# A change to a kernel

A Trainium2 kernel in Tile. Each change is traced through the code before it is run; then its result is given, and at the end why.

## The inputs

From the reference program:

~~~python
D_MODEL = 1024
BATCH = 1
SEQ = 256
DEPTH = 2
GRID_W = 64
CTX_LEN = 256
N_Q_HEADS = 8
N_KV_HEADS = 2
GQA_GROUP = N_Q_HEADS // N_KV_HEADS
HEAD_DIM = 64
ATTN_W = N_Q_HEADS * HEAD_DIM
KV_W = N_KV_HEADS * HEAD_DIM
ROPE_THETA = 10000.0
Q_BLOCK = 128
ATTN_SCALE = HEAD_DIM ** -0.5
CHUNK = 128
SG_GROUPS = 4
SG_GROUP_W = 128
SG_W = SG_GROUPS * SG_GROUP_W
FT_GROUPS = 4
FT_GROUP_W = 128
FT_W = FT_GROUPS * FT_GROUP_W
N_BRANCH = 3
BRANCH_W = 512
OFF_Q = 0
OFF_K = OFF_Q + ATTN_W
OFF_V = OFF_K + KV_W
OFF_U = OFF_V + KV_W
OFF_SGV = OFF_U + SG_W
OFF_FT = OFF_SGV + SG_W
OFF_GATE = OFF_FT + FT_W
IN_W = OFF_GATE + N_BRANCH * D_MODEL
D_FF = 2816
N_EXPERTS = 8
TOP_K = 2
D_FF_EXPERT = 3584
N_DENSE = (DEPTH + 1) // 2
N_MOE = DEPTH // 2
DEEPNORM_ALPHA = (2 * DEPTH) ** 0.25
DEEPNORM_BETA = (8 * DEPTH) ** -0.25
LN_EPS = 1e-6
RMS_EPS = 1e-6
kernel_name = "hybrid_gated_attn_sgmlp_fourier_moe_dit"
_drawn_inputs = setup_inputs
def setup_inputs(seed: int = 0) -> dict:
    key = jax.random.key(seed)
    ks = jax.random.split(key, 24)
    def nrm(k, shape, scale):
        return jax.random.normal(k, shape, jnp.float32) * scale
    d = D_MODEL
    col_scale = jnp.ones((IN_W,), jnp.float32).at[OFF_V:OFF_V + KV_W].set(DEEPNORM_BETA)
    return {
        'x': nrm(ks[0], (BATCH, SEQ, d), 1.0),
        'c': nrm(ks[1], (BATCH, d), 1.0),
        'ctx': nrm(ks[2], (BATCH, CTX_LEN, d), 1.0),
        'c_ctx': nrm(ks[3], (d,), 1.0),
        'w_mod': nrm(ks[4], (DEPTH, d, 6 * d), d ** -0.5),
        'b_mod': nrm(ks[5], (DEPTH, 6 * d), 0.02),
        'w_in': nrm(ks[6], (DEPTH, d, IN_W), d ** -0.5) * col_scale,
        'q_norm': 1.0 + nrm(ks[7], (DEPTH, HEAD_DIM), 0.02),
        'k_norm': 1.0 + nrm(ks[8], (DEPTH, HEAD_DIM), 0.02),
        'sg_w': nrm(ks[9], (DEPTH, SG_GROUPS, CHUNK, CHUNK), CHUNK ** -0.5),
        'sg_b': 1.0 + nrm(ks[10], (DEPTH, SG_GROUPS, CHUNK), 0.02),
        'w_branch': nrm(ks[11], (DEPTH, N_BRANCH, BRANCH_W, d), BRANCH_W ** -0.5),
        'w_out': nrm(ks[12], (DEPTH, d, d), d ** -0.5 * DEEPNORM_BETA),
        'ln1_g': 1.0 + nrm(ks[13], (DEPTH, d), 0.02),
        'ln1_b': nrm(ks[14], (DEPTH, d), 0.02),
        'ln2_g': 1.0 + nrm(ks[15], (DEPTH, d), 0.02),
        'ln2_b': nrm(ks[16], (DEPTH, d), 0.02),
        'ffn_w_gate': nrm(ks[17], (N_DENSE, d, D_FF), d ** -0.5),
        'ffn_w_up': nrm(ks[18], (N_DENSE, d, D_FF), d ** -0.5 * DEEPNORM_BETA),
        'ffn_w_down': nrm(ks[19], (N_DENSE, D_FF, d), D_FF ** -0.5 * DEEPNORM_BETA),
        'router': nrm(ks[20], (N_MOE, d, N_EXPERTS), d ** -0.5),
        'exp_w_gate': nrm(ks[21], (N_MOE, N_EXPERTS, d, D_FF_EXPERT), d ** -0.5),
        'exp_w_up': nrm(ks[22], (N_MOE, N_EXPERTS, d, D_FF_EXPERT), d ** -0.5 * DEEPNORM_BETA),
        'exp_w_down': nrm(ks[23], (N_MOE, N_EXPERTS, D_FF_EXPERT, d), D_FF_EXPERT ** -0.5 * DEEPNORM_BETA),
    }
def setup_inputs(seed=0):
    import zlib
    import numpy as np
    out = dict(_drawn_inputs(seed))
    spreads = {}
    factors = {'ctx': 8.0, 'b_mod': 3.443, 'q_norm': 38.826, 'k_norm': 38.886, 'sg_b': 24.69}
    for name, (base, spread) in spreads.items():
        noise = np.random.default_rng([zlib.crc32(name.encode()), seed]).standard_normal(out[name].shape)
        drawn = base * np.exp(spread * noise) if base else spread * noise
        out[name] = __import__('jax').numpy.asarray(drawn.astype(out[name].dtype))
    for name, factor in factors.items():
        out[name] = (out[name] * factor).astype(out[name].dtype)
    return out
~~~

## The kernel

This version passes the check below. Parts that the changes do not touch are left out, as marked.

~~~python
from collections import deque
from contextlib import ExitStack, contextmanager
from itertools import islice
import concourse.bass as bass
import concourse.tile as tile
from concourse import mybir
from concourse.bass import ds
F32 = mybir.dt.float32
F32R = mybir.dt.float32r
BF = mybir.dt.bfloat16
I32 = mybir.dt.int32
AF = mybir.ActivationFunctionType
OP = mybir.AluOpType
AX = mybir.AxisListType
D = 1024
T = 256
FF = 2816
FE = 3584
NE = 8
EPS = 1e-6
ALPHA = 4.0 ** 0.25
DEPTH = 2
# ... lines 23 to 30 stand in the diff
)
U_FT, U_SGV, U_U, U_Q, U_KV, U_GATE = 0, 2, 4, 6, 8, 9
MOD_GROUPS = ((0, 2), (1, 3), (4, 5), (6, 8), (7, 9), (10, 11))
class Act:
    def __init__(self, hi=None, lo=None):
        self.h, self.l = hi or [], lo or []
    def parts(self, kt, b):
        i, j = divmod(kt, 4)
        s = slice(b * 128, (b + 1) * 128)
        return self.h[i][:, j, s], self.l[i][:, j, s] if self.l else None
class Joint:
    def __init__(self):
        self.h, self.l = [], []
    def parts(self, kt, b):
        i, j = divmod(kt, 2)
        s = slice(b * 128, (b + 1) * 128)
        return self.h[i][:, j, s], self.l[i][:, j, s]
class Pair:
    def __init__(self, kind):
        self.kind, self.flat, self.aT, self.sums, self.work, self.done = kind, {}, {}, None, {}, 0
        self.shared = self.py = None
        self.small = (False, kind == 'mixed')
class Mixed:
    def __init__(self, first, second):
        self.first, self.second = first, second
    def parts(self, kt, i):
        if i:
            return self.second[:, kt, :], None
        return self.first[:, 0, kt, :], self.first[:, 1, kt, :]
class Side:
    def __init__(self, gen):
        self.gen, self.done, self.result = gen, False, None
    def step(self):
        if not self.done:
            try:
                next(self.gen)
            except StopIteration as e:
                self.done, self.result = True, e.value
def ahead(gen, n):
    q = deque()
    for item in gen:
        q.append(item)
        if len(q) > n:
            yield q.popleft()
    yield from q
def mixer_units(l, s):
    inu = lambda u, n=512: [(('w_inu', l, u + i), n) for i in range(n // 256)]
    one = lambda u: [(('w_inu', l, u), 512)]
    P = one(U_FT) + one(U_SGV) + one(U_FT + 1) + one(U_SGV + 1) + inu(U_U) + inu(U_Q)
    if s == 'L':
        P += inu(U_KV, 256) * 2
    gate = lambda n, hh: inu(U_GATE + (n * 2 + hh) * 2)
    branch = lambda n, hh: [(('w_branchu', l, n, hh), 512)]
    for n in (2, 1):
        for hh in range(2):
            P += gate(n, hh) + branch(n, hh)
    P += gate(0, 0) + gate(0, 1) + branch(0, 0) + branch(0, 1)
    return P + [(('w_outu', l, u), 512) for u in range(4)]
def ffn_units():
    f = lambda a, b, n=512: [(('ffnu', u), n) for u in range(a, b)]
    up = lambda c: f(4 * c, 4 * c + 4) if c < 5 else f(20, 22, 256)
    last = up(5) + f(30, 33, 1024)
    return up(0) + up(0) + up(1) + f(22, 26) + up(2) + up(3) + f(26, 30) + up(4) + last + last
class Net:
    def __init__(self, ctx, tc, I, O):
        self.tc, self.nc, self.I, self.O = tc, tc.nc, I, O
        self.side, self.slow, self.ticks, self.slow_every = deque(), deque(), 0, 3
# ... lines 98 to 104 stand in the diff
        self.xp = pool("xp", bufs=4)
        self.psum = [tc.tile_pool(name=n, bufs=b, space=bass.MemoryType.PSUM)
                     for n, b in (("ps", 4), ("sd", 2), ("pt", 2))]
        self.ps, self.sd, self.pt = (p.__enter__() for p in self.psum)
        self.dram = pool("dr", bufs=1, space=bass.MemoryType.DRAM)
    def t4(self, shape, dt=F32):
        return self.t4p.tile(shape, dt, name="t4", tag="t4")
    def t2(self, shape, dt=F32):
        return self.t2p.tile(shape, dt, name="t2", tag="t2")
    def kt4(self, shape, dt=F32):
        return self.mixc.tile(shape, dt, name="kt4", tag="kt4", bufs=2)
    def g4(self, shape, dt=F32):
        return self.g4p.tile(shape, dt, name="g4", tag="g4")
    def u2(self, shape, dt=F32):
        return self.u2p.tile(shape, dt, name="u2", tag="u2")
    def sm(self, shape, dt=F32):
        return self.smp.tile(shape, dt, name="sm", tag="sm")
    def mmps(self, shape=(128, 512), dt=F32):
        return self.ps.tile(list(shape), dt, name="mm", tag="mm")
    def sdps(self, shape=(128, 512), dt=F32):
        return self.sd.tile(list(shape), dt, name="sd", tag="sd")
    def trps(self, shape=(128, 4, 128), dt=F32):
        return self.pt.tile(list(shape), dt, name="tr", tag="tr")
    def act_tiles(self, act, t4=None):
        t4 = t4 or self.t4
        act.h.append(t4([128, 4, 256], F32R))
        act.l.append(t4([128, 4, 256], F32R))
    def spawn(self, gen, queue=None):
        w = Side(gen)
        (self.side if queue is None else queue).append(w)
        return w
    def spawn_first(self, gen):
        w = Side(gen)
        self.side.appendleft(w)
        return w
    def spawn_slow(self, gen):
        w = Side(gen)
        self.slow.append(w)
        return w
    def need(self, w):
        while not w.done:
            w.step()
        return w.result
    def after(self, works):
        for w in works:
            while not w.done:
                w.step()
                yield
    def tick(self):
        self.ticks += 1
        self.credit = min(self.credit + self.rate, 4.0)
        while self.credit >= 1.0:
            while self.side and self.side[0].done:
                self.side.popleft()
            if not self.side:
                break
            self.side[0].step()
            self.credit -= 1.0
        if self.ticks // self.slow_every != (self.ticks - 1) // self.slow_every:
            while self.slow and self.slow[0].done:
                self.slow.popleft()
            if self.slow:
                self.slow[0].step()
    def split(self, hi, lo, src):
        self.nc.scalar.activation(hi, src, AF.Copy)
        self.nc.vector.tensor_sub(lo, src, hi.bitcast(F32))
    def mm3(self, out, a, w, first, last):
        (ah, al), (wh, wl) = a, w
        mm = self.nc.tensor.matmul
        mm(out, ah, wh, start=first, stop=False)
        mm(out, ah, wl, start=False, stop=False)
        mm(out, al, wh, start=False, stop=last)
    def tr(self, out, src):
        self.nc.tensor.transpose(out, src, self.ident)
# ... lines 179 to 186 left out
                    hi = self.hip.tile([128, a2, n], F32R, name="hi", tag="hi")
# ... lines 188 to 191 left out
        w, o, hi, lo = next(self.stream)
# ... lines 193 to 198 left out
    def linear(self, act, units, n, outs, k0=0, first=True, last=True):
        a = 2048 // n
        nk = a * len(units)
        for u, what in enumerate(units):
            for _ in range(2):
                o, hi, lo = self.half(what)
                for b, out in outs:
                    for j in range(hi.shape[1]):
                        kt = u * a + o + j
                        self.mm3(out, act.parts(k0 + kt, b), (hi[:, j, :], lo[:, j, :]),
                                 first and kt == 0, last and kt == nk - 1)
# ... lines 210 to 253 left out
        nc, I, c = self.nc, self.I, self.const
# ... lines 255 to 279 left out
        nc, I, c = self.nc, self.I, self.mixc
# ... lines 281 to 290 left out
        hi = c.tile([128, 2, 128], F32R, name="dch")
# ... lines 292 to 298 left out
    def layer_consts(self, l):
        nc, I, c = self.nc, self.I, self.mixc
# ... lines 301 to 304 left out
        self.sgb = c.tile([128, 4], F32, name="sgb", bufs=2)
        nc.sync.dma_start(self.sgb, I['sg_bT'][l])
        self.gn, self.tab = {}, {}
        for w in ('q', 'k'):
            g = c.tile([128, 64], F32, name=w + "g", bufs=2)
            nc.sync.dma_start(g, I[w + '_norm'][l].partition_broadcast(128))
            t = c.tile([128, 2, 2, 64], F32, name=w + "tab", bufs=2)
# ... lines 312 to 318 left out
    def g_mod(self, l, g, acc=None, load=None):
        nc, I = self.nc, self.I
# ... lines 321 to 344 left out
        mc = self.const.tile([128, 2, 2, 4], F32, name=f"mc{g}", bufs=2)
# ... lines 346 to 380 left out
    def g_modulate(self, act, tiles, l, s, which, t4=None, kind=None):
# ... lines 382 to 406 left out
        ps = [self.mmps((128, n)) for _ in range(2)]
# ... lines 408 to 434 left out
        ps = self.zcols(l, act, U_KV, 256)
# ... lines 436 to 466 left out
        ps = self.zcols(l, act, U_Q)
# ... lines 468 to 538 left out
        py = None
# ... lines 540 to 552 left out
    def g_sgv(self, gs):
# ... lines 554 to 556 left out
        for b in range(2):
            g = gs[b]
# ... lines 559 to 603 left out
    def g_fourier(self, fh, fl):
# ... lines 605 to 608 left out
        for g in range(0, 6, 2):
            if g < 4:
                p = self.sdps((128, 2, 256))
                for i in range(2):
                    gs = slice((g + i) * 128, (g + i + 1) * 128)
                    for b in range(2):
                        self.mm3(p[:, i, :], (fh[:, b, gs], fl[:, b, gs]), self.dl[b], b == 0, b == 1)
# ... lines 616 to 634 left out
        ps = self.zcols(l, act, U_GATE + (n * 2 + hh) * 2)
# ... lines 636 to 639 left out
    def out_kept(self, aT, ps, w, b, u):
        for o, hi, lo in (k[1:] for k in w if k[0] == u):
            for j in range(2):
                self.mm3(ps[b][u % 2], aT.parts(4 * (u // 2) + o + j, b), (hi[:, j, :], lo[:, j, :]),
# ... lines 644 to 658 left out
    def residual_half(self, x, hh, p, gate, alpha, sums=None):
# ... lines 660 to 662 left out
        nc.vector.tensor_mul(t, p, gate[:, s])
# ... lines 664 to 683 left out
    def mixer(self, l, s, act, kv_c=None, early=None):
        nc, I = self.nc, self.I
        self.rate = (1.9, 1.85, 1.95)[2 * l + (s == 'C')]
        zf, zv = ([self.mmps() for _ in range(2)] for _ in range(2))
        lin = lambda u, z, k: self.linear(act, [('w_inu', l, u + k)], 512, list(enumerate(z)), k0=4 * k,
                                          first=k == 0, last=k == 1)
# ... lines 690 to 704 left out
        gs = []
        for b in range(2):
            g = self.u2([128, 4, 128])
            nc.scalar.activation(g, zv[b].rearrange("p (g d) -> p g d", d=128), AF.Gelu_apprx_tanh)
            gs.append(g)
        sv = self.spawn(self.g_sgv(gs))
        ps = self.zcols(l, act, U_U)
# ... lines 712 to 742 left out
        ps = [[self.mmps() for _ in range(2)] for _ in range(2)]
# ... lines 744 to 749 left out
        for u in range(4):
            if u == 2:
                self.need(tr)
            self.linear(aT, [('w_outu', l, u)], 512, [(b, ps[b][u % 2]) for b in range(2)],
                        k0=4 * (u // 2), first=u < 2, last=u >= 2)
        return [self.finish(s, ps, rows)]
    def ffn(self, sL, sC):
        nc, I = self.nc, self.I
        acts, aT = {'L': self.need(sL)}, Joint()
        def up(c, ss):
# ... lines 760 to 766 left out
            gs = []
            for w in range(2):
# ... lines 769 to 785 left out
                for g, p in enumerate(z):
                    if w == 0:
                        a = self.u2([128, 2, 256])
                        nc.scalar.activation(a, p, AF.Silu)
                        gs.append(a)
                    else:
                        nc.vector.tensor_mul(gs[g], gs[g], p)
            t0 = 2 * (c % 2)
            for g, a in enumerate(gs):
# ... lines 795 to 800 left out
        def down(p):
            for hh in range(2):
                ps = [self.mmps() for _ in range(4)]
                for k in range(2):
                    self.linear(aT, [('ffnu', 22 + 4 * p + 2 * hh + k)], 512, list(enumerate(ps)), k0=4 * k,
                                first=k == 0, last=k == 1)
                for i, s in enumerate('LC'):
                    for b in range(2):
                        self.residual_half(self.x[s][b], hh, ps[2 * i + b], rows[s], ALPHA if p == 0 else 1.0)
            aT.h.clear()
            aT.l.clear()
# ... lines 812 to 818 left out
        down(0)
        up(2, 'LC')
        up(3, 'LC')
        down(1)
# ... lines 823 to 825 left out
        def last(s):
# ... lines 827 to 831 left out
            for k in range(3):
                for _ in range(2):
                    o, hi, lo = self.half(('ffnu', 30 + k))
                    kt = 2 * k + o
                    for b in range(2):
                        for hh in range(2):
                            c = slice(hh * 512, (hh + 1) * 512)
                            self.mm3(ps[b][hh], aT.parts(kt, b + 2 * (s == 'C')), (hi[:, 0, c], lo[:, 0, c]),
# ... lines 840 to 842 left out
        return last
    def moe_consts(self):
        nc, I, c = self.nc, self.I, self.moec
# ... lines 846 to 851 left out
        self.iota = {'whole': it[:, 0:3:2], 'mixed': it[:, 0:2], 'tiny': it[:, 3:5]}
# ... lines 853 to 857 left out
        self.before = ld('before', [128, 2, 8, 8])
# ... lines 859 to 862 left out
    def last_out(self, aT, rows, ps, w):
# ... lines 864 to 909 left out
        last = turn(0, xn0)
        with self.tc.issue_after(last.ins):
# ... lines 912 to 934 left out
        mm = nc.tensor.matmul
# ... lines 936 to 968 left out
        for i, most in ((0, 64.5), (1, 32.5)):
            V.scalar_tensor_tensor(few[:, i, :], p[:, 16:24], most, a[:, 2 * STATIC_PAIRS - 3 + i, :],
                                   op0=OP.is_gt, op1=OP.mult)
        V.tensor_reduce(k[:, 0:1], few.rearrange("p a b -> p (a b)"), op=OP.add, axis=AX.X)
        self.kind = c.tile([128, 1], I32, name="kind")
        V.scalar_tensor_tensor(self.kind, ld[:, 0:1], 2.0, k[:, 0:1], op0=OP.mult, op1=OP.add)
        gid = self.t2([128, 2, 8])
        V.scalar_tensor_tensor(gid, ib[:, None, :].to_broadcast([128, 2, 8]), 128.0,
                               p[:, 0:16].rearrange("p (b e) -> p b e", b=2), op0=OP.mult, op1=OP.add)
        for k in range(2):
            t = self.t2([128, 2, 8])
            V.scalar_tensor_tensor(t, rank, float(k), gid, op0=OP.is_equal, op1=OP.mult)
            V.tensor_reduce(self.gms[:, 0, k, :], t, op=OP.add, axis=AX.X)
        return L, rank, valid
    def choices(self, L, rank, valid, j0):
        nc, c = self.nc, self.moec
        V = nc.vector
        np_ = self.sm([128, 1])
        V.tensor_reduce(np_, valid[:, :, 0], op=OP.add, axis=AX.X)
        V.tensor_scalar_max(self.npairs, np_, float(STATIC_PAIRS))
        ms = self.sm([128, 2, 2])
        for k in range(2):
            t = self.sm([128, 2, 8])
            V.scalar_tensor_tensor(t, rank, float(k), L, op0=OP.is_equal, op1=OP.mult)
            V.tensor_reduce(ms[:, k, :], t, op=OP.add, axis=AX.X)
        d = self.sm([128, 2])
        V.tensor_sub(d, ms[:, 1, :], ms[:, 0, :])
        ex = self.sm([128, 2])
        nc.scalar.activation(ex, d, AF.Exp)
        V.tensor_scalar_add(d, ex, 1.0)
        V.reciprocal(self.gate[:, 0, :], d)
        V.tensor_mul(self.gate[:, 1, :], ex, self.gate[:, 0, :])
        for j in set(range(1, STATIC_PAIRS + 1)) - {j0}:
            V.tensor_scalar_add(self.gms[:, j], self.gms[:, 0], -256.0 * j)
    def long(self, shape, dt):
        if self.nlong == self.longs:
            return self.t4(shape, dt)
        self.nlong += 1
        return self.longp.tile(shape, dt, name="long", tag="long", bufs=self.longs)
    def g_pair_prep(self, gm, t4=None, kind='whole'):
        nc = self.nc
        iota = self.iota[kind]
        G = []
        for b in range(2):
            t = self.t2([128, 2, 128])
            nc.vector.tensor_scalar(t, iota, gm[:, 0, b:b + 1], None, op0=OP.is_equal)
            g = self.gp.tile([128, 256], F32R, name="G", tag="G", bufs=4)
            nc.vector.scalar_tensor_tensor(g.rearrange("p (a t) -> p a t", a=2), iota, gm[:, 1, b:b + 1], t,
                                           op0=OP.is_equal, op1=OP.add)
            G.append(g)
        n = 128 if kind == 'tiny' else 256
        def gathered(kt2):
            p = self.trps([128, 2, n])
            for m in range(2):
                c = slice((2 * kt2 + m) * 128, (2 * kt2 + m + 1) * 128)
                for b in range(2):
                    for i in range(2):
                        nc.tensor.matmul(p[:, m, :], self.xs[b][i][:, c], G[b][:, :n], start=b + i == 0,
                                         stop=b + i == 2)
            return p
        if kind == 'tiny':
            act = self.t4([128, 8, 128])
            for kt2 in range(4):
                self.modulated(act[:, 2 * kt2:2 * kt2 + 2, :], gathered(kt2), 1, 'L', 1, kt2)
                yield
            return act, G
        act = Act()
        yield from self.g_modulate(act, gathered, 1, 'L', 1, t4, kind)
        return act, G
    def g_pair_gates(self, gm, G, tiny=False):
        nc = self.nc
        V = nc.vector
        p = self.trps([128, 2, 256], F32R)
        for i in range(2):
            for b in range(2):
                nc.tensor.transpose(p[:, i, b * 128:(b + 1) * 128], G[b][:, i * 128:(i + 1) * 128], self.identr)
        GT = self.gp.tile([128, 2, 256], F32R, name="GT", tag="GT")
        nc.scalar.activation(GT, p.bitcast(F32), AF.Copy)
        yield
        ge = [self.sm([128, 4]) for _ in range(3)]
        for i in range(3):
            V.tensor_scalar(ge[i], gm.rearrange("p k b -> p (k b)"), 128.0 * i, None, op0=OP.is_ge)
        gc = self.sm([128, 2, 2])
        for i in range(2):
            t = self.sm([128, 4])
            V.tensor_sub(t, ge[i], ge[i + 1])
            V.tensor_mul(t, t, self.gate.rearrange("p k b -> p (k b)"))
            V.tensor_add(gc[:, i, :], t[:, 0:2], t[:, 2:4])
        gs = self.gp.tile([128, 2, 2, 2], F32R, name="gs", tag="gs")
        V.tensor_copy(gs[:, :, :, 0], gc)
        V.tensor_sub(gs[:, :, :, 1], gc, gs[:, :, :, 0].bitcast(F32))
        p = self.trps([128, 2, 2])
        gate = self.gp.tile([128, 2], F32, name="gslot", tag="gslot")
        if tiny:
            for i in range(2):
                for h in range(2):
                    for b in range(2):
                        nc.tensor.matmul(p[:, i, :], G[b][:, h * 128:(h + 1) * 128], gs[:, i, b, :],
                                         start=h + b == 0, stop=h + b == 2)
            for i in range(2):
                s = slice(64 * i, 64 * i + 64)
                V.tensor_reduce(gate[s, 0:1], p[s, i, :], op=OP.add, axis=AX.X)
            yield
            return GT, gate
        for i in range(2):
            for b in range(2):
                nc.tensor.matmul(p[:, i, :], G[b][:, i * 128:(i + 1) * 128], gs[:, i, b, :], start=b == 0, stop=b == 1)
        V.tensor_reduce(gate, p, op=OP.add, axis=AX.X)
        yield
        return GT, gate
    def scatter(self, ys, GT, alpha, b, hh, sums=None):
        p = self.mmps()
        if 'tiny' in ys:
            for k in range(2):
                self.nc.tensor.matmul(p, GT[:, hh, b * 128:(b + 1) * 128], ys['tiny'][k], start=k == 0, stop=k == 1)
        else:
            for i in range(2):
                for k in range(2):
                    self.nc.tensor.matmul(p, GT[:, i, b * 128:(b + 1) * 128], ys[i, hh][k],
                                          start=i + k == 0, stop=i + k == 2)
        self.residual_half(self.x['L'][b], hh, p, self.m5, alpha, sums)
    def g_scatter(self, ys, GT, alpha):
        for hh in range(2):
            for b in range(2):
                self.scatter(ys, GT, alpha, b, hh)
                yield
    def g_final(self, ys, GT, alpha, g, beta):
        nc = self.nc
        sums = [self.sm([128, 2]) for _ in range(2)]
        for hh in range(2):
            for b in range(2):
                self.scatter(ys, GT, alpha, b, hh, sums[b])
            yield
        nm = [self.stats_by_sum(self.x['L'][b], sums[b]) for b in range(2)]
        for b in range(2):
            nmu, r = nm[b]
            y = self.t4([128, 1024])
            for hh in range(2):
                s = slice(hh * 512, (hh + 1) * 512)
                nc.vector.scalar_tensor_tensor(y[:, s], self.x['L'][b][:, s], nmu, g[:, s], op0=OP.add, op1=OP.mult)
            for hh in range(2):
                s = slice(hh * 512, (hh + 1) * 512)
                nc.vector.scalar_tensor_tensor(y[:, s], y[:, s], r, beta[:, s], op0=OP.mult, op1=OP.add)
                nc.sync.dma_start(self.O['out'][0, b * 128:(b + 1) * 128, s], y[:, s])
            yield
    def pair_regs(self, j):
        nc = self.nc
        jj = slice(j, j + 1) if isinstance(j, int) else ds(j, 1)
        ex = [nc.sync.value_load(self.ei[0:1, i, jj], min_val=0, max_val=NE - 1) for i in range(2)]
        return ex, {k: getattr(nc, k).value_load(self.ldb[0:1, jj], min_val=0, max_val=1)
                    for k in ('sync', 'scalar', 'vector')}
    def expert_halves(self, plan, one=None, tiny=()):
        nc = self.nc
        regs = {} if one is None else {0: ([one], None)}
        singles = deque(u for j, u in plan if j == 0) if one is not None else ()
        kept = {}
        def parts(u, rs, rv=None):
            n = 512 if u < 56 else 1024
            hi = self.hip.tile([128, 1024 // n, n], F32R, name="hi", tag="hi")
            lo = self.lop.tile([128, 1024 // n, n], F32R, name="lo", tag="lo")
            hf, lf = (a.rearrange("p a n -> p (a n)") for a in (hi, lo))
            nc.scalar.activation(hf, rs, AF.Copy)
            nc.vector.tensor_sub(lf, rs if rv is None else rv, hf.bitcast(F32))
            return hi, lo
        for j, u in plan:
            key = j if isinstance(j, int) else 'loop'
            if key not in regs:
                regs[key] = self.pair_regs(j)
            ex, ldb = regs[key]
            if one is not None and j == 0:
                if u not in kept:
                    raw = self.rawp.tile([128, 2, 1024], F32, name="rp", tag="rp")
# ... lines 1141 to 1145 left out
                hi, lo = parts(u, kept.pop(u))
# ... lines 1147 to 1149 left out
            raw = self.rawp.tile([128, 2, 1024], F32, name="rp", tag="rp")
            for i in range(2):
                nc.sync.dma_start(raw[:, i, :], self.I['expu'][ds(ex[i], 1), u].squeeze(0),
                                  **({'cond': ldb['sync']} if i and j not in tiny else {}))
            if j in tiny:
                yield from ((i, raw[:, i, :], None) for i in range(2))
                continue
            yield 0, *parts(u, raw[:, 0, :])
            yield 1, *parts(u, *(raw[:, ds(ldb[k], 1), :].squeeze(1) for k in ('scalar', 'vector')))
    def gate_up_one(self, P, c):
        nc = self.nc
        gs = []
        for w in range(2):
# ... lines 1163 to 1175 left out
            for g in range(2):
                if w == 0:
                    t = self.u2([128, 2, 256])
                    nc.scalar.activation(t, z[g], AF.Silu)
                    gs.append(t)
                else:
                    nc.vector.tensor_mul(gs[g], gs[g], z[g])
        P.aT[c] = act = Act()
        self.act_tiles(act)
        def split():
            for g in range(2):
                self.split(act.h[0][:, 2 * g:2 * g + 2, :], act.l[0][:, 2 * g:2 * g + 2, :], gs[g])
# ... lines 1188 to 1190 left out
    def gate_up(self, P, c):
        nc = self.nc
        zs = []
        for w in range(2):
            z = [self.mmps() for _ in range(2)]
            zs.append(z)
            for k in range(0, 8, 2):
                yield
                for i, hi, lo in islice(self.stream, 2):
                    for m in range(2):
                        self.mm3(z[i], P.act.parts(k + m, i), (hi[:, m, :], lo[:, m, :]), k + m == 0, k + m == 7)
                    self.tick()
            if w == 0:
                gs = []
                for i in range(2):
                    t = self.u2([128, 512])
                    nc.scalar.activation(t, z[i], AF.Silu)
                    gs.append(t)
        for i in range(2):
            nc.vector.tensor_mul(gs[i], gs[i], zs[1][i])
        P.flat[c] = self.spawn_first(self.g_turned(gs))
# ... lines 1212 to 1215 left out
    def mm_item(self, P, i, out, x, w, first, last):
        if P.small[i]:
            self.nc.tensor.matmul(out, x[0], w[0], start=first, stop=False)
            self.nc.tensor.matmul(out, x[0], w[1], start=False, stop=last)
        else:
            self.mm3(out, x, w, first, last)
# ... lines 1222 to 1225 left out
    def gate_up_mixed(self, P, c):
        nc = self.nc
        gs = []
        def item(z):
# ... lines 1230 to 1233 left out
            gs.append(t)
        def gate(z):
            yield from item(z)
            nc.scalar.activation(gs[0][0:64], gs[0][0:64], AF.Silu)
        def up(z, a, b):
# ... lines 1239 to 1243 left out
            nc.vector.tensor_mul(gs[0][0:64], gs[0][0:64], gs[1][0:64])
            yield
            p = self.trps([128, 4, 1, 64])
            for k in range(4):
                nc.tensor.transpose(p[:, k, 0, :], gs[0][0:64, k * 128:(k + 1) * 128], self.ident[0:64, 0:64])
            self.split_halves(b, p)
            return a, b
        for w in range(2):
            self.settle(P)
            z = [self.mmps() for _ in range(2)]
            for k in range(0, 8, 2):
                yield
                for i, hi, lo in islice(self.stream, 2):
                    for m in range(2):
                        kt = k + m
                        self.mm_item(P, i, z[i], P.act.parts(kt, i), (hi[:, m, :], lo[:, m, :]), kt == 0, kt == 7)
                    self.tick()
            if w == 0:
                g = self.u2([128, 512])
                nc.scalar.activation(g, z[0], AF.Silu)
                P.flat[c] = self.spawn_first(gate(z[1]))
# ... lines 1265 to 1301 left out
    def down_tiny(self, P, cs):
        if P.py is None:
            P.py = self.mmps()
        for c in cs:
            for k in range(4):
                yield
                if k == 0:
                    self.need(P.flat.pop(c))
                    t = P.aT.pop(c)[:, c % 4]
                h, q = divmod(k, 2)
                raws = [r for _, r, _ in islice(self.stream, 2)]
                for i in range(2):
                    x = t[:, q, 64 * i + 32 * h:64 * i + 32 * h + 32]
                    for hh in range(2):
                        o = 64 * i + 32 * hh
                        self.nc.tensor.matmul(P.py[o:o + 32, :], x, raws[i][:, hh * 512:(hh + 1) * 512],
                                              start=c + k == 0, stop=c + k == 9)
                self.tick()
                self.tick()
        return P.py
    def g_turned(self, gs):
        t = self.t4([128, 4, 256])
        for b in range(2):
            p = self.trps()
            for c in range(4):
                self.tr(p[:, c, :], gs[b][:, c * 128:(c + 1) * 128])
# ... lines 1328 to 1344 left out
    def down(self, P, cs, last=False):
        py = [[self.mmps() for _ in range(2)] for _ in range(2)]
        parts = {}
        def prepare(c):
            parts[c] = self.spawn_first(self.g_parts(P, c) if P.kind in ('whole', 'mixed') else
                                        self.after([P.flat.pop(c)]))
        prepare(cs[0])
        for n, c in enumerate(cs):
            for k in range(4):
                yield
                if k == 0:
                    self.need(parts[c])
                    if n + 1 < len(cs):
                        prepare(cs[n + 1])
                    act = P.aT.pop(c)
                split = last and c == cs[-1] and k >= 2
                if split and k == 3:
                    continue
                units = list(islice(self.stream, 4)) if split else islice(self.stream, 2)
                for hs in ((0,), (1,)) if split else ((0, 1),):
                    for m, (i, hi, lo) in enumerate(units):
                        kt = k + m // 2
                        for hh in hs:
                            s = slice(hh * 512, (hh + 1) * 512)
                            x, w = act.parts(kt, i), (hi[:, 0, s], lo[:, 0, s])
                            first, end = n == 0 and kt == 0, c == cs[-1] and kt == 3
                            self.mm_item(P, i, py[i][hh], x, w, first, end)
                        self.tick()
        return py
    def partial(self, P, py):
        nc = self.nc
        if P.kind == 'tiny':
            return
        first = P.sums is None
        if first:
            P.sums = [self.t4([128, 1024]) for _ in range(2)]
        for i in range(2):
            for hh in range(2):
                s = P.sums[i][:, hh * 512:(hh + 1) * 512]
                if first:
                    nc.scalar.activation(s, py[i][hh], AF.Copy)
                else:
                    nc.vector.tensor_add(s, s, py[i][hh])
    def weighed(self, P, py):
        nc = self.nc
        GT, gate = self.need(P.gates)
        if P.kind == 'tiny':
            y = self.t4([128, 2, 512], F32R)
            nc.scalar.activation(y[:, 0, :], py, AF.Copy, scale=gate[:, 0:1])
            nc.vector.scalar_tensor_tensor(y[:, 1, :], py, gate[:, 0:1], y[:, 0, :].bitcast(F32),
                                           op0=OP.mult, op1=OP.subtract)
            return {'tiny': (y[:, 0, :], y[:, 1, :])}, GT
        if P.sums is not None:
            self.partial(P, py)
        ys = {}
        for hh in range(2):
            for i in range(2):
                y = self.t4([128, 2, 512], F32R)
                yh, yl = y[:, 0, :], y[:, 1, :]
                v = py[i][hh] if P.sums is None else P.sums[i][:, hh * 512:(hh + 1) * 512]
                nc.scalar.activation(yh, v, AF.Copy, scale=gate[:, i:i + 1])
                nc.vector.scalar_tensor_tensor(yl, v, gate[:, i:i + 1], yh.bitcast(F32),
                                               op0=OP.mult, op1=OP.subtract)
                ys[i, hh] = (yh, yl)
        return ys, GT
    def start_pair(self, prep, gm, kind='whole'):
        P = Pair(kind)
        P.act, G = self.need(prep)
        P.gates = self.spawn(self.g_pair_gates(gm, G, kind == 'tiny'))
        return P
    def moe(self, logits):
        nc, c = self.nc, self.moec
        gms = self.gms
        routed = self.route(logits)
        self.npairs = c.tile([128, 1], I32, name="npairs")
        self.gate = c.tile([128, 2, 2], F32, name="gate")
        self.m5 = c.tile([128, 1024], F32, name="m5")
        first = nc.sync.value_load(self.ei[0:1, 0, 0:1], min_val=0, max_val=NE - 1)
        for p in reversed(self.psum):
# ... lines 1424 to 1434 stand in the diff
                    self.experts(routed, SCHEDULE[2])
        g = c.tile([128, 2, 2], F32, name="gidv")
        nc.vector.tensor_copy(g, gms[:, STATIC_PAIRS])
        n = nc.values_load(self.npairs[0:1, 0:1], min_val=STATIC_PAIRS, max_val=MAX_PAIRS)
        with self.weight_pools(5, 4, 0), self.tc.For_i(STATIC_PAIRS, n) as it:
            self.stream = ahead(self.expert_halves([(it, u) for u in range(84)]), 2)
            P = self.start_pair(self.spawn(self.g_pair_prep(g)), g)
            for x in range(7):
                deque(self.gate_up(P, x), 0)
            rows = [self.row(self.I[r][1]) for r in ('ln2_g', 'ln2_b')]
            ys, GT = self.weighed(P, self.need(Side(self.down(P, list(range(7)), True))))
            self.need(self.spawn(self.g_final(ys, GT, 1.0, *rows)))
            nc.vector.tensor_scalar_add(g, g, -256.0)
    @contextmanager
    def weight_pools(self, raw, split, long):
        with ExitStack() as ctx:
            pool = lambda name, bufs: ctx.enter_context(self.tc.tile_pool(name=name, bufs=bufs))
            self.rawp, self.hip, self.lop = pool("rawp", raw), pool("whi", split), pool("wlo", split)
            self.ps, self.pt = (ctx.enter_context(self.tc.tile_pool(name=n, bufs=b, space=bass.MemoryType.PSUM))
                                for n, b in (("ps", 6), ("pt", 2)))
            self.tight = False
            self.longp, self.nlong, self.longs = pool("long", 1) if long else None, 0, long
            yield
    def experts(self, routed, schedule, one=None, small=False):
        nc, gms = self.nc, self.gms
        kinds = {0: 'whole' if one is None else 'one'}
        if small:
            kinds.update({STATIC_PAIRS - 2: 'mixed', STATIC_PAIRS - 1: 'tiny'})
        work = {'whole': self.gate_up, 'one': self.gate_up_one, 'mixed': self.gate_up_mixed, 'tiny': self.gate_up_tiny}
        def prep(j):
            kind = kinds.get(j, 'whole')
            return self.g_pair_prep(gms[:, j], None if j else self.long, 'whole' if kind == 'one' else kind)
        order = [[('abcd'.index(w[0]), w[1], [int(x) for x in w[2:]]) for w in t.split('+')]
                 for t in schedule.split()]
        j0 = order[0][0][0]
        if j0:
            nc.vector.tensor_scalar_add(gms[:, j0], gms[:, 0], -256.0 * j0)
        preps = {j0: Side(prep(j0))}
        self.need(preps[j0])
        self.choices(*routed, j0)
        def m5():
            self.gate_row(1, 1, 'L', self.m5)
            yield
        self.slow.append(Side(m5()))
        self.rate = 1.0
        span = {'u': (0, 8), 'g': (0, 4), 'h': (4, 8)}
        def units(j, w, cs):
            return [56 + 4 * c + k for c in cs for k in range(4)] if w == 'd' else \
                [8 * c + k for c in cs for k in range(*span[w])]
        def merged(parts):
            us = [units(*p) for p in parts]
            return [(i, u) for _, i, u in sorted(((k + 0.5) / len(v), i, u) for i, v in enumerate(us)
                                                 for k, u in enumerate(v))]
        def up(P, w, cs):
            for c in cs:
                if c not in P.work:
                    P.work[c] = work[P.kind](P, c)
                    next(P.work[c])
                for _ in range(*span[w]):
                    yield
                    next(P.work[c], None)
            if w in 'uh' and cs[-1] == 6:
                P.act = P.shared = None
        steps = [t for t in order if t[0][1] != 'p']
        self.stream = ahead(self.expert_halves([(t[i][0], u) for t in steps for i, u in merged(t)], one,
                                               [j for j in kinds if kinds[j] == 'tiny']), 2)
        pairs, sc, alpha = {}, None, ALPHA
        for n, parts in enumerate(order):
            if parts[0][1] == 'p':
                preps[parts[0][0]] = self.spawn(prep(parts[0][0]))
                continue
            last = n == len(order) - 1
            rows = [self.row(self.I[r][1]) for r in ('ln2_g', 'ln2_b')] if last else None
            gens = []
            self.tight = len(parts) > 1 and any(p[1] == 'd' for p in parts)
            for j, w, cs in parts:
                if j not in pairs:
# ... lines 1512 to 1518 stand in the diff
                j, w, cs = parts[i]
                try:
                    next(gens[i])
                    continue
                except StopIteration as e:
                    py = e.value
                if w != 'd':
                    continue
                P = pairs[j]
                P.done += len(cs)
                if P.done < 7:
                    self.partial(P, py)
                    continue
                ys, GT = self.weighed(P, py)
                sc = self.spawn(self.g_final(ys, GT, alpha, *rows) if last else self.g_scatter(ys, GT, alpha))
                alpha = 1.0
                del pairs[j], P
        self.need(sc)
        for w in list(self.side) + list(self.slow):
            self.need(w)
        self.side.clear()
        self.slow.clear()
    def run(self, upto=99):
        tc = self.tc
        self.mc, self.gd = {}, {}
        rawpool = tc.tile_pool(name="raw", bufs=4)
        g4pool = tc.tile_pool(name="g4", bufs=2)
        mixpool = tc.tile_pool(name="mixc", bufs=1)
        hipool = tc.tile_pool(name="whi", bufs=4)
        lopool = tc.tile_pool(name="wlo", bufs=4)
        pools = (hipool, lopool, rawpool, g4pool, mixpool)
        self.hip, self.lop, self.rawp, self.g4p, self.mixc = (p.__enter__() for p in pools)
        self.setup()
        self.stream = ahead(self.halves(mixer_units(0, 'L') + mixer_units(0, 'C') + ffn_units() +
                                        mixer_units(1, 'L')), 2)
        self.load_x('L')
        self.mod_bias()
        nL = Side(self.g_norm(self.x['L']))
        self.need(nL)
        xT = []
        for kt2 in range(4):
            t = self.t2([128, 2, 256])
            self.nc.scalar.activation(t, self.x_turned(nL.result, kt2), AF.Copy)
            xT.append(t)
        self.need(Side(self.g_mod(0, 0)))
        hL = Act()
        mL = Side(self.g_modulate(hL, lambda k: xT[k], 0, 'L', 0))
        for _ in range(2):
            mL.step()
        def load(src):
            w = [self.t4([128, 2, 512]) for _ in range(2)]
            for i in range(2):
                self.nc.sync.dma_start(w[i].rearrange("p a n -> p (a n)"), src[:, i * 1024:(i + 1) * 1024])
            return w
        modB = Side(self.g_mod(0, 1, self.sdps, load))
        calls = []
        def early():
            calls.append(1)
            if len(calls) == 1:
                modB.step()
                modB.step()
                def rest():
                    self.need(modB)
                    yield
                    self.need(mL)
                self.side.append(Side(rest()))
            elif len(calls) == 2:
                self.need(modB)
                self.need(mL)
            else:
                self.load_x('C')
                self.mix_consts()
                self.layer_consts(0)
                calls.append(self.modulate([], 0, 'C', 0))
# ... lines 1593 to 1603 left out
        last = self.ffn(sL, sC)
        wL = last('L')
# ... lines 1606 to 1608 left out
        wC = last('C')
# ... lines 1610 to 1617 left out
        with ExitStack() as ctx:
            pool = lambda name, bufs: ctx.enter_context(tc.tile_pool(name=name, bufs=bufs))
            self.moec = pool("moec", 1)
            self.gp = pool("gp", 2)
# ... lines 1622 to 1627 left out
def host_arrays(inputs):
# ... lines 1629 to 1702 left out
    tiny = np.full((2, 2, 2, 32), -1e6, f)
    for h in range(2):
        tiny[h, :, h] = t[:, 0, :32]
    out['iota'] = np.tile(np.concatenate([it, tiny.reshape(2, 128)])[None], (128, 1, 1))
# ... lines 1707 to 1716 left out
    I = {k: nc.dram_tensor("in_" + k, a.shape, mybir.dt.from_np(a.dtype), kind="ExternalInput").ap()
         for k, a in arrays.items()}
# ... lines 1719 to 1724 left out
~~~

## The check

Each version is built for the chip and then run in the instruction-level simulator with its race detector on. The run must end, and the outputs must be finite and agree with the reference within bounds. A version can fail by a data race, a semaphore race, a deadlock, NaN or inf, wrong values, a read of memory that it has not written, or a refusal by the build. The simulator fills memory that was never written with NaN and refuses most reads of bytes that still belong to an earlier tile. Tile gives a tile its slot at its first write; tiles of one tag take their slots in the order in which the code first writes them, while other ready work may be reordered; a deadlock over slots is found when the kernel is built. The race detector takes semaphore waits and drains, with what follows from them, as order. Queue order serves between TensorE's matmuls and transposes, except in the row-tile case below; on another engine it does not order a compute instruction's write after an earlier compute instruction's read, whatever the distance. It also counts as data races, when nothing orders them, two engines on one PSUM bank and 32-partition quadrant, reads included; two matmuls from different row tiles of one tiling mode into one bank and quadrant; and two Pool instructions in which different Q7 cores both read or both write the same 16 partitions, the cores being counted from each operand's start partition. A wait on an engine's compute instruction covers its earlier compute instructions. Most reads of SBUF or PSUM bytes last written under another tensor's name are refused, padding included.

## Change 1, to the kernel above

~~~diff
--- before.py
+++ after.py
@@ -23,8 +23,8 @@
 STATIC_PAIRS = 4
 MAX_PAIRS = 6
 SCHEDULE = (
-    'bu0123456 cp ap bd0123456 cu01+au0 cu23+au1 cu4 cu56+ad01 dp cd0123456+au2 du0123+au34 du456+ad234 '
-    'dd0123+au56 dd45+ad56 dd6',
+    'bu01 dp bu23456+du0 cp ap bd0123456+du1 cu0123456+au0 cd0123456+au1 du2+ad01 du34+au2 du56+au34 '
+    'dd0123+ad234 dd4+au56 dd5+ad56 dd6',
     'au0 bp au1 bu012 ad01 bu345 au2 bu6 cp bd0123456 au3 cu01 ad23 cu234 au4 cu56 dp cd0123456 au5 du0 '
     'ad45 du123 au6 du45 ad6 du6 dd0123456',
     'au0123456 bp ad0123456 bu0123456 cp bd0123456 cu0123456 dp cd0123456 du0123456 dd0123456',
@@ -98,7 +98,7 @@
         self.rate, self.credit = 1.0, 0.0
         pool = lambda name, **k: ctx.enter_context(tc.tile_pool(name=name, **k))
         self.const = pool("const", bufs=1)
-        self.t4p = pool("t4", bufs=18)
+        self.t4p = pool("t4", bufs=20)
         self.t2p = pool("t2", bufs=7)
         self.u2p = pool("u2", bufs=4)
         self.smp = pool("sm", bufs=16)
@@ -1424,11 +1424,11 @@
             p.__exit__(None, None, None)
         kind = nc.values_load(self.kind[0:1, 0:1], min_val=0, max_val=3)
         with self.tc.If(kind < 1) as cmp:
-            with self.tc.block(schedule_with_timeline_sim=True), self.weight_pools(5, 5, 0):
+            with self.tc.block(schedule_with_timeline_sim=True), self.weight_pools(5, 4, 0):
                 self.experts(routed, SCHEDULE[0], first, True)
         with cmp.Else():
             with self.tc.If(kind < 2) as cmp2:
-                with self.tc.block(schedule_with_timeline_sim=True), self.weight_pools(5, 4, 3):
+                with self.tc.block(schedule_with_timeline_sim=True), self.weight_pools(5, 4, 1):
                     self.experts(routed, SCHEDULE[1], first)
             with cmp2.Else():
                 with self.tc.block(schedule_with_timeline_sim=True), self.weight_pools(5, 4, 0):
@@ -1512,7 +1512,7 @@
                     pairs[j] = self.start_pair(preps.pop(j), gms[:, j], kinds.get(j, 'whole'))
                 tiny = pairs[j].kind == 'tiny'
                 g = up(pairs[j], w, cs) if w != 'd' else \
-                    self.down_tiny(pairs[j], cs) if tiny else self.down(pairs[j], cs, last)
+                    self.down_tiny(pairs[j], cs) if tiny else self.down(pairs[j], cs, last and len(parts) == 1)
                 next(g)
                 gens.append(g)
             for i, _ in merged(parts):
~~~

### Trace

1. Hunks in order.
   - `SCHEDULE[0]`: reorders pairs a–d. d's prep and first up chunks move forward. It touches the order of first writes for tags `tr`, `mm`, `G`, `GT`, `gs`, `gslot`, `t4`.
   - `t4` pool: 18 to 20 slots, 4096 bytes each per partition.
   - Kind 0: `weight_pools(5, 5, 0)` to `(5, 4, 0)`, `whi` and `wlo` losing one 4 KiB slot each.
   - Kind 1: `long` 3 to 1.
   - `self.down(..., last)` becomes `last and len(parts) == 1`.

2. Chunk coverage of the new string.
   - b: up 01, 23456; down all.
   - c: up all; down all.
   - a: up 0, 1, 2, 34, 56; down 01 after up 0 and 1, down 234 after up 34, down 56 after up 56.
   - d: up 0, 1, 2, 34, 56; down 0123, 4, 5, 6.
   Every `P.aT.pop(c)` follows its up chunk, and each `P.done` reaches 7. For d, `start=c + k == 0` fires at c=0,k=0 and `stop=c + k == 9` at c=6,k=3. Numbering is sound.

3. Does the `last` edit matter? The final token `dd6` is tiny and takes `down_tiny`. In the other strings the final token has one part, so the value is unchanged there.

4. Space: kind 0 gains 8 KiB in `t4` and loses 8 KiB in `whi`/`wlo`. Kind 1 gains 8 KiB and loses two `long` slots; `long` falls back to `t4` through `if self.nlong == self.longs`. Kind 2 and the loop gain 8 KiB with nothing given back; the whole SBUF total cannot be formed, as many constants are left out.

5. PSUM `mm`, six slots. For `dd0123+ad234`, d's `P.py` takes one and a's `py` takes four, leaving one for a scatter. Before, `dd45+ad56` had the same 1+4. That count closes.

6. Per-pair tiles in `gp`. `self.gp = pool("gp", 2)`; `G` overrides with `bufs=4`, while `GT`, `gs` and `gslot` have two slots each. `GT` is written in `g_pair_gates` and read last by `scatter`; `gslot` is read last in `weighed`. Each pair therefore holds both from its gates until its down is finished. How many pairs are live at once?

7. Old string: b is finished before `cu01+au0` starts c and a. c is finished by `cd0123456+au2`, then `du0123+au34` starts d. At most two are live: c,a and then a,d.

8. New string: `bu01` starts b (`GT` 1). `bu23456+du0` starts d (`GT` 2), held until `dd6`. `bd0123456+du1` finishes b and spawns its `g_scatter`, which frees one slot. `cu0123456+au0` calls `start_pair` for c and then a. c's gates take the freed slot. a's gates ask for a third `GT` while d and c hold both. The same holds for `gslot`.

9. Could this be only a delay? `self.side` is FIFO apart from `spawn_first` items, and its entries are b's scatter, c's gates, a's gates. The step has 64 units from c and a, with ticks throughout, so a's gates are traced early in c's seven up chunks. Their instructions are:
   - `p = self.trps([128, 2, 256], F32R)`, transposes written, read by `nc.scalar.activation(GT, ...)`, which waits for a `GT` slot;
   - `p = self.trps([128, 2, 2])`, matmuls written, read by `V.tensor_reduce(gate, p, ...)`, which waits for a `gslot` slot.
   `gs` is freed by its own matmuls, so the second `p` is not blocked from being written.

10. The `pt` pool is `("pt", 2)`. Both `tr` slots now hold a's unread products. c's later chunks need `p = self.trps([128, 4, 1, 64])` in `up`, which comes after them in the tag order. c's `gslot` is freed only by `weighed` after `cd0123456`, which consumes those transposed activations. c's `GT` is freed only by its scatter, later still.

11. Can d free its slots instead? d's `gslot` and `GT` are read only after `dd6`, and `dd6` needs a's and c's steps traced before it plus further `tr` tiles for du2 onward (tiny's printed lines are partial; c's cycle suffices). The cycle is: a's `tr` tiles wait on `gslot`/`GT`, those wait on c's weighing and scatter, and these wait on `tr`. Reordering ready work cannot break it, since first writes of one tag keep code order.

12. Rest: `G` with four slots is released after each pair's gates, so b, d, c, a rotate for the first four tiles; a's `G` comes after c's and needs d's gates only. `self.gate` and `gms[:, 3]` are written in `choices` before `dp`. `alpha` goes to b's scatter first. No further fault shows.

13. Weighing: three pairs d, c, a are live on two-slot tags, and the two PSUM `tr` slots close the cycle on the small branch, which is always built. The scheduler is expected to find no slot and report a deadlock at build, before any value is computed.

Verdict before the run: it deadlocks (chance of passing: 7 in 100).

### Result

The version deadlocked.

~~~text
DeadlockException: Deadlock detected!
Tile GT_13579 (needed by I-13580, InstActivation from kernel.py::1046) is waiting for a slot of tag 'GT' (without tag= or offset=, a tile's tag is its name) of pool 'gp' (bufs=2); all of that tag's slots are held by GT_11262, GT_13518.
Tile gslot_13613 (needed by I-13618, InstTensorReduce from kernel.py::1076) is waiting for a slot of tag 'gslot' (without tag= or offset=, a tile's tag is its name) of pool 'gp' (bufs=2); all of that tag's slots are held by gslot_11283, gslot_13547.
Tile tr_13769 (needed by I-13770, InstMatmult from kernel.py::178) is waiting for a slot of tag 'tr' (without tag= or offset=, a tile's tag is its name) of pool 'pt' (bufs=2); all of that tag's slots are held by tr_13574, tr_13612.
Tile u2_14001 (needed by I-14004, InstTensorTensor from kernel.py::1215) is waiting for a slot of tag 'u2' (without tag= or offset=, a tile's tag is its name) of pool 'u2' (bufs=4); all of that tag's slots are held by u2_13623, u2_13662, u2_13886, u2_13903.
Tile mm_14118 (needed by I-14141, InstMatmult from kernel.py::1218) is waiting for a slot of tag 'mm' (without tag= or offset=, a tile's tag is its name) of pool 'ps' (bufs=6); all of that tag's slots are held by mm_13445, mm_13446, mm_13889, mm_13980, mm_13981, mm_14117.
Tile hi_14190 (needed by I-14192, InstActivation from kernel.py::1130) is waiting for a slot of tag 'hi' (without tag= or offset=, a tile's tag is its name) of pool 'whi' (bufs=4); all of that tag's slots are held by hi_14107, hi_14137, hi_14158, hi_14179.
Tile rp_14328 (needed by I-14329, InstDMACopy from kernel.py::1152) is waiting for a slot of tag 'rp' (without tag= or offset=, a tile's tag is its name) of pool 'rawp' (bufs=5); all of that tag's slots are held by rp_14021, rp_14187, rp_14245, rp_14286, rp_14307.
If the tiles on a line above must be live at the same time, raise bufs= for their tag or give some of them another tag.
  line 1720, in kernel: with _tile.TileContext(nc) as tc:
~~~

## Trying a fix

Steps 8 to 11 found this: GT_11262 and gslot_11283 are d's, GT_13518 and gslot_13547 c's, and GT_13579 and gslot_13613 a's; tr_13574 and tr_13612 close the cycle. The tiny pair needs slots of its own, taken from kind 0's pool.

~~~diff
--- before.py
+++ after.py
@@ -1043,5 +1043,5 @@
             for b in range(2):
                 nc.tensor.transpose(p[:, i, b * 128:(b + 1) * 128], G[b][:, i * 128:(i + 1) * 128], self.identr)
-        GT = self.gp.tile([128, 2, 256], F32R, name="GT", tag="GT")
+        GT = (self.rawp if tiny else self.gp).tile([128, 2, 256], F32R, name="GT", tag="GT", bufs=1 if tiny else 2)
         nc.scalar.activation(GT, p.bitcast(F32), AF.Copy)
         yield
@@ -1059,5 +1059,5 @@
         V.tensor_sub(gs[:, :, :, 1], gc, gs[:, :, :, 0].bitcast(F32))
         p = self.trps([128, 2, 2])
-        gate = self.gp.tile([128, 2], F32, name="gslot", tag="gslot")
+        gate = (self.rawp if tiny else self.gp).tile([128, 2], F32, name="gslot", tag="gslot", bufs=1 if tiny else 2)
         if tiny:
             for i in range(2):
~~~

Only d is tiny, so one slot of each tag in `rawp` holds it to the end, while b, c and a share two in `gp`. Kind 0's total rises by about 2 KiB but stays below kind 1's, which this leaves alone. The main risk is `t4`: a's activations and first turned chunk, c's activations and seven turned chunks and d's tiles come to about 19 of 20 before b's four weighed tiles, and left-out lines could add more. Chance of passing: 66 in 100.

The patched version passed the check.

The run confirms that d's own `GT` and `gslot` slots in `rawp` end the slot deadlock, and that the branches fit in space; it was not run on a chip. The patch cures the fault, adds no order and keeps the whole change, for about 2 KiB more in kind 0. The forecast's count of 19 of 20 `t4` slots rests in part on left-out lines, so the pass does not prove it. The two edits were not tested apart.

## Why change 1 failed

The deciding rule is Tile's, as the check states it: a tag has `bufs` slots, given at first write in code order, so reordering ready work cannot let a later tile of that tag pass a blocked one. The old schedule was protected by starting d only after c's down, so no more than two pairs were live on `GT` and `gslot`.

On a chip. The build stops while the instructions are being ordered, so no program exists and nothing reaches a chip.

The trace in hindsight. Steps 8 to 10 decided it.

Step 12 is false in "b, d, c, a rotate for the first four tiles": each pair writes two `G` tiles, so four pairs write eight, and the first four belong to b and d. The verdict is unaffected.

The waiting tile that the message names is written in `tr`, by another transpose than the one step 10 quotes; its caller for c is likely in left-out lines, and step 10 does not depend on which of the two waits first. Steps 4 and 11 lean on left-out parts for the space total and the tiny pair's transposes. The patched version settles the space doubt, as it builds and passes with `t4` at 20 slots.

To carry over. When a reordered schedule starts a pair earlier or finishes it later, count the pairs live at each token against `bufs` for every tag held from `g_pair_gates` to `weighed` or `scatter`, and check what a blocked gate computation leaves occupied in PSUM.
